# A change to a kernel

A Trainium2 kernel in raw Bass. Each change is traced through the code before it is run; then its result is given, and at the end why.

## The inputs

From the reference program:

~~~python
D_MODEL = 1024
BATCH = 1
SEQ = 512
DEPTH = 2
DEC_BATCH = 8
DEC_SEQ = 4
PAST_LEN = 4096
PAGE_SIZE = 128
GDN_HEADS = 4
GDN_DK = 128
GDN_DV = 128
GLA_HEADS = 4
GLA_DK = 64
GLA_DV = 128
GLA_GATE_RANK = 16
GLA_GATE_NORMALIZER = 16.0
SSD_HEADS = 8
SSD_HEADDIM = 64
SSD_GROUPS = 2
SSD_DSTATE = 128
CONV_WIDTH = 4
CHUNK = 64
D_FF = 2816
N_BRANCHES = 3
NORM_EPS = 1e-6
GDN_QK = GDN_HEADS * GDN_DK
GDN_V = GDN_HEADS * GDN_DV
GDN_CONV_DIM = 2 * GDN_QK + GDN_V
GLA_QK = GLA_HEADS * GLA_DK
GLA_V = GLA_HEADS * GLA_DV
SSD_INNER = SSD_HEADS * SSD_HEADDIM
SSD_BC = SSD_GROUPS * SSD_DSTATE
SSD_CONV_DIM = SSD_INNER + 2 * SSD_BC
IN_SIZES = (GDN_CONV_DIM, GDN_V, GDN_HEADS, GDN_HEADS,
            GLA_QK, GLA_QK, GLA_V, GLA_V, GLA_GATE_RANK,
            SSD_INNER, SSD_CONV_DIM, SSD_HEADS,
            N_BRANCHES * D_MODEL)
D_IN = sum(IN_SIZES)
kernel_name = 'hybrid_gdn_gla_ssd_macaron_step'
~~~

The reference program's inputs, by name, type and shape:

~~~text
x_prompt: float32 [1, 512, 1024]
x_sample: float32 [8, 4, 1024]
state_gdn_conv: float32 [2, 8, 3, 1536]
state_gdn: float32 [2, 8, 4, 128, 128]
state_gla: float32 [2, 8, 4, 64, 128]
state_ssd_conv: float32 [2, 8, 3, 1024]
state_ssd: float32 [2, 8, 8, 64, 128]
ffn1_norm_pre: float32 [2, 1024]
ffn1_norm_post: float32 [2, 1024]
ffn1_w_gate: float32 [2, 1024, 2816]
ffn1_w_up: float32 [2, 1024, 2816]
ffn1_w_down: float32 [2, 2816, 1024]
mix_norm_pre: float32 [2, 1024]
mix_norm_post: float32 [2, 1024]
w_in: float32 [2, 1024, 8224]
b_merge: float32 [2, 3, 1024]
gdn_conv_w: float32 [2, 1536, 4]
gdn_A_log: float32 [2, 4]
gdn_dt_bias: float32 [2, 4]
gdn_norm: float32 [2, 128]
gla_gate_up: float32 [2, 16, 256]
gla_gate_bias: float32 [2, 256]
gla_norm: float32 [2, 128]
ssd_conv_w: float32 [2, 1024, 4]
ssd_conv_b: float32 [2, 1024]
ssd_A_log: float32 [2, 8]
ssd_dt_bias: float32 [2, 8]
ssd_D: float32 [2, 8]
ssd_norm: float32 [2, 512]
w_br_gdn: float32 [2, 512, 1024]
w_br_gla: float32 [2, 512, 1024]
w_br_ssd: float32 [2, 512, 1024]
w_out: float32 [2, 1024, 1024]
ffn2_norm_pre: float32 [2, 1024]
ffn2_norm_post: float32 [2, 1024]
ffn2_w_gate: float32 [2, 1024, 2816]
ffn2_w_up: float32 [2, 1024, 2816]
ffn2_w_down: float32 [2, 2816, 1024]
~~~

## The kernel

This version passes the check below. Parts that the changes do not touch are left out, as marked.

~~~python
from contextlib import ExitStack
import concourse.bass as bass
import numpy as np
from concourse import mybir
P = 128
D_MODEL, DEPTH, D_FF = 1024, 2, 2816
SEQ, DEC_BATCH, DEC_SEQ = 512, 8, 4
# ... lines 8 to 13 stand in the diff
C = 128
CHUNKS = SEQ // C
STEPS = CHUNKS + 1
HEADS = 4
SSD_HEADS = 8
GDN_SCALE, GLA_SCALE = 128 ** -0.5, 64 ** -0.5
GLA_NORMALIZER = 16.0
CONV = 4
LEVELS, SAMPLE_LEVELS = 7, 2
GQ, GK, GV, GZ = 0, 4, 8, 12
LQ, LK, LV, LG = 16, 18, 20, 24
SZ, SX, SB, SC = 28, 32, 36, 38
# ... lines 26 to 40 left out
UPS, DOWNS = 2 * KF, 3 * KD
FFN_BLOCKS = UPS + DOWNS
B_FFN1, B_PROJ = 0, FFN_BLOCKS
B_MERGE = B_PROJ + 4 + 40
B_OUT = B_MERGE + 6 * KD
B_FFN2 = B_OUT + KD
BLOCKS = B_FFN2 + FFN_BLOCKS
RAW, SPLIT = 4, 2
DOWN_K = (8, 8, 6)
# ... lines 50 to 52 left out
MULT, ADD, SUB, MIN, MAX = ALU.mult, ALU.add, ALU.subtract, ALU.min, ALU.max
# ... lines 54 to 60 left out
        self.layer, self.n, self.states, self.levels = layer, n, states, levels
# ... lines 62 to 77 left out
FIRST = 0
# ... lines 79 to 84 left out
def trunk(nc, io):
    ctx = ExitStack()
    with ctx:
        base = -(-nc.sbuf_base // 64) * 64
        def at(name, offset, shape, dt=F32):
            return nc.alloc_sbuf_tensor_at(name, shape, dt, offset=base + offset)
        def sem(name):
            return ctx.enter_context(nc.semaphore(name))
        TB = T * 4
# ... lines 94 to 100 left out
        RING = place[0]
        raw = put("raw", [P, RAW, KD, P])
        wh = put("wh", [P, SPLIT, KD, P], F32R)
        wl = put("wl", [P, SPLIT, KD, P], F32R)
        cst = put("cst", [P, NCONST])
        prm = put("prm", [P, NPRM])
        rstd = put("rstd", [P, T])
        RSTD_POST = place[0]
        rstd_post = put("rstd_post", [P, T])
        nega = put("nega", [P, 1])
        cw = put("cw", [P, 16])
        cb = put("cb", [P, 4])
        bm = put("bm", [P, 6])
        R = place[0]
        assert base + R + 68 * TB <= nc.sbuf_usable_end, (base + R + 68 * TB, nc.sbuf_usable_end)
        def row(name, r, shape, dt=F32, more=0):
# ... lines 117 to 122 stand in the diff
        sil, prod = row("sil", 60, [P, 2, T]), row("prod", 62, [P, 2, T])
        proj = row("proj", 16, [P, TILES, T])
        PADW = 3 + SEQ + DEC_BATCH * (3 + DEC_SEQ)
        CW = PADW - 3
        pad = row("pad", 60, [P, 4, PADW])
        cacc = row("cacc", 57, [P, 2, PADW])
        cs_in = row("cs_in", 65, [P, CONV_TILES, DEC_BATCH, 3])
        cs_p = row("cs_p", 66, [P, CONV_TILES, 3])
        cs_s = row("cs_s", 66, [P, CONV_TILES, DEC_BATCH, 3], more=256)
        assert 4 * 4 * PADW <= 5 * TB and 2 * 4 * PADW <= 3 * TB
        sp, se, sl = (row(s, 16 + SX + i, [P, T]) for i, s in enumerate(("sp", "se", "sl")))
        cm = at("cm", RSTD_POST, [P, T])
# ... lines 135 to 145 left out
        gla_sample = dict(
            {n: at(f"t_{n}", RING + 17408 + 1024 * i, [P, 256]) for i, n in enumerate("gk a kt".split())},
            vt=at("t_vt", RING + 26624, [P, 512]),
            **{n: at(f"t_{n}", RING + 28672 + 256 * i, [P, 2 * SAMPLE]) for i, n in enumerate("bt eb er qs qe kd ks".split())},
            dl=at("t_dl", RING + 30464, [P, SAMPLE_LEVELS, 2 * SAMPLE]),
            att=at("t_att", RING + 30976, [P, HEADS * SAMPLE]),
            rc=at("t_rc", R + 58 * TB, [P, SAMPLE]), vc=at("t_vc", R + 58 * TB + 128, [P, 4 * SAMPLE]),
# ... lines 153 to 155 left out
        gla_prompt = dict(
            dl=at("l_dl", F0, [P, LEVELS, 256]),
# ... lines 158 to 160 left out
            rc=at("l_rc", R + 58 * TB, [P, P]))
# ... lines 162 to 172 left out
        nsq = row("nsq", 0, [P, 4, T])
        nrs = [row(f"nrs{i}", r, [P, 4, T]) for i, r in enumerate((12, 4, 20))]
        nt = [row(f"nt{i}", r, [P, 4, T]) for i, r in enumerate((8, 8, 16))]
        oh = [row(f"oh{i}", 16 + r, [P, 4, T], F32R) for i, r in enumerate((GV, LG, SX))]
        ol = [row(f"ol{i}", 16 + r, [P, 4, T], F32R) for i, r in enumerate((GZ, SB, SZ))]
        mh, ml = row("mh", 16 + GQ, [P, KD, T], F32R), row("ml", 16 + LQ, [P, KD, T], F32R)
        sg, mt_, mac = row("sg", 60, [P, 2, T]), row("mt", 62, [P, 1, T]), row("mac", 63, [P, 2, T])
        ps = ctx.enter_context(nc.psum_tensor("ps", [P, 8, 512], F32))
        ident, tri, rev = (cst[:, a:a + P] for a in (IDENT, TRI, REV))
        ones = cst[:, ONES:ONES + P]
        epsc = cst[:, EPSC:EPSC + 1]
        def pair(slot):
# ... lines 185 to 190 stand in the diff
        raw_full = [sem(f"raw_full{i}") for i in range(RAW)]
        hi_done, lo_done = sem("hi_done"), sem("lo_done")
        blk_done = sem("blk_done")
        sq_ready, sum_ready, ln_ready, rstd_ready = (sem(s) for s in ("sq_ready", "sum_ready", "ln_ready", "rstd_ready"))
        x_tmp, x_done = sem("x_tmp"), sem("x_done")
        hf_ready, hh_ready, hl_ready = sem("hf_ready"), sem("hh_ready"), sem("hl_ready")
# ... lines 197 to 212 stand in the diff
        st_in = [sem(f"st_in{b}") for b in range(3)]
        st_prompt, st_out = sem("st_prompt"), sem("st_out")
        n_ = {s: sem("o_" + s) for s in ("yz", "sq", "ss", "ln", "rs", "t", "tz", "hi", "lo")}
        sg_done, mac_tmp, mac_done, mh_done, ml_done, bm_ready = (
            sem(s) for s in ("sg_done", "mac_tmp", "mac_done", "mh_done", "ml_done", "bm_ready"))
        saved = sem("saved")
        def value(eng, v):
            eng.compute_val(v)
            eng.wait_ge(started, 1)
            return v
        def further(eng, v):
            eng.compute_val(v)
            eng.wait_ge(loaded, 32)
            return v
        block = ctx.enter_context(nc.Block())
        @block.sync
        def _(sp_):
            sp_.dma_start(cst[:], io["cst"]).then_inc(loaded, 16)
            sp_.dma_start(x[:], io["x"].rearrange("p (k t) -> p k t", k=KD)).then_inc(loaded, 16)
            def blocks(layer, first, i, nks, source):
                for j, nk in enumerate(nks):
                    sp_.wait_ge(lo_done, value(sp_, layer * BLOCKS + i * len(nks) + (first + j + 1)))
                    sp_.dma_start(raw[:, j % RAW, 0:nk, :], source(j)).then_inc(raw_full[j % RAW], 16)
            def tiles(name, index):
                return io[name][bass.ds(index, 1)].rearrange("a p (k m) -> p (a k) m", m=P)
            def ffn(layer, which, first):
# ... lines 239 to 241 left out
                k0 = np.cumsum((0,) + DOWN_K)
# ... lines 243 to 246 left out
            def save_prompt_states(layer):
                for name, cols, live in (("gdn", 512, gs), ("gla", 256, ls), ("ssd", 512, ss_)):
                    sp_.dma_start(io["out_p_" + name][bass.ds(layer, 1)].rearrange("a p n -> (a p) n"), live[:, 0:cols]).then_inc(st_prompt, 16)
# ... lines 250 to 272 left out
                       lambda j: tiles("narrow", layer)[:, 2 * j:2 * j + 2, :])
# ... lines 274 to 292 left out
        def _(pool):
            def blocks(layer, first, i, nks):
                for j, nk in enumerate(nks):
                    src = raw[:, j % RAW, 0:nk, :].rearrange("p k m -> p (k m)")
# ... lines 297 to 299 left out
                    pool.wait_ge(raw_full[j % RAW], value(pool, layer * (BLOCKS // RAW * 16) + i * (turns * 16) + 16 * ((first + j) // RAW + 1)))
                    pool.wait_ge(blk_done, further(pool, layer * BLOCKS + i * len(nks) + (first + j + 1)))
                    pool.tensor_scalar(hi, src, 1.0, 1.0, MULT, MULT).then_inc(hi_done, 1)
                    pool.wait_ge(hi_done, value(pool, layer * BLOCKS + i * len(nks) + (first + j + 1)))
                    pool.tensor_tensor(lo, src, hi.bitcast(F32), SUB).then_inc(lo_done, 1)
# ... lines 305 to 320 left out
        def _(pe):
            pe.wait_ge(loaded, 32)
            def products(j, slot, ks, moving, start, stop, ready=None):
                for n, k in enumerate(ks):
                    if ready:
                        ready(n)
                    mh_, ml_ = moving(n)
                    a, b = start and n == 0, stop and n == len(ks) - 1
                    halves_of = [(ps[:, 2 * slot + h, 0:HALF], slice(h * HALF, (h + 1) * HALF)) for h in range(2)]
                    for out, c in halves_of:
                        pe.matmul(out, wh[:, j % SPLIT, k, :], mh_[:, c], start=a, stop=False)
                    for out, c in halves_of:
                        pe.matmul(out, wh[:, j % SPLIT, k, :], ml_[:, c], start=False, stop=False)
                    for out, c in halves_of:
                        last = pe.matmul(out, wl[:, j % SPLIT, k, :], mh_[:, c], start=False, stop=b)
                return last
# ... lines 337 to 342 stand in the diff
                return ready
            def h_tiles(k):
                return hh[:, k, :], hl[:, k, :]
            def add_squares(src, start=False, stop=False):
                for h in range(2):
                    last = pe.matmul(ps[:, 6 + h, 0:HALF], ones, src[:, h * HALF:(h + 1) * HALF],
                                     start=start, stop=stop, skip_group_check=True)
                return last
            def eps_first():
                for h in range(2):
                    pe.matmul(ps[:, 6 + h, 0:HALF], ones, cst[:, EPSROW:EPSROW + 1].to_broadcast([P, HALF]),
                              start=True, stop=False, skip_group_check=True)
            def pre_stats(layer, stage):
                for k in range(KD):
                    pe.wait_ge(sq_ready, value(pe, layer * (6 * KD) + (stage * KD + k + 1)))
                    if k == 0:
# ... lines 359 to 374 stand in the diff
                            pe.wait_ge(sq_ready, value(pe, layer * (6 * KD) + i * 4 + (stage * KD + m)))
                            add_squares(sq[:, m - 1, :])
                    pe.wait_ge(sq_ready, value(pe, layer * (6 * KD) + i * 4 + (stage * KD + 4)))
                    add_squares(sq[:, 3, :], stop=True).then_inc(sum_ready, 1)
                turn(FIRST)
                with pe.Fori(1, 2) as i:
                    turn(i)
            def ffn(layer, which, first):
# ... lines 383 to 391 stand in the diff
                def ready(k):
# ... lines 393 to 400 stand in the diff
                    cst[:, TRI_S:TRI_S + 32], cst[:, REV_S:REV_S + 32])
                pe.wait_ge(both["cc"], value(pe, step.once + 1))
                pe.transpose(ps[0:n, 2, 0:P], cc[:, 0:n], ident).then_inc(both["tmp"], 1)
                yield
                pe.wait_ge(both["tm"], value(pe, step.once + 1))
# ... lines 406 to 408 left out
                pe.wait_ge(g_["sq"], value(pe, step.once + 1))
# ... lines 410 to 419 left out
            def gdn(step):
# ... lines 421 to 429 left out
                pe.wait_ge(g_["qk"], value(pe, o + 1))
# ... lines 431 to 443 left out
                def through_state(bank, h, src):
                    c = slice(h * n, (h + 1) * n)
                    return pe.matmul(ps[:, bank, c], s_of(h, 0), src[:, c], start=(h == 0), stop=(bank == 3),
                                     skip_group_check=True)
# ... lines 448 to 545 left out
            def gla(step):
# ... lines 547 to 594 left out
                for h in range(HEADS):
                    r = slice(64 * (h % 2), 64 * (h % 2) + 64)
                    g = h // 2
                    for b in range(step.states):
                        s_b = ls[r, g * P:(g + 1) * P] if step.prompt else gla_states[r, b // 2, b % 2, g * P:(g + 1) * P]
                        pe.matmul(ps[:, 4 + h % 2, g * n + b * w_:g * n + (b + 1) * w_], s_b,
                                  L["qe"][r, g * n + b * w_:g * n + (b + 1) * w_], start=(b == 0), stop=False,
                                  skip_group_check=True)
# ... lines 603 to 627 left out
            def ssd(step):
# ... lines 629 to 657 left out
                for h in range(SSD_HEADS):
                    r = slice(64 * (h % 2), 64 * (h % 2) + 64)
                    t = h // 2
                    for b in range(step.states):
                        s_b = ss_[:, h * 64:(h + 1) * 64] if step.prompt else ssd_states[:, b, h * 64:(h + 1) * 64]
                        pe.matmul(ps[r, 6, t * n + b * w_:t * n + (b + 1) * w_], s_b,
                                  S["ce"][:, h * n + b * w_:h * n + (b + 1) * w_], start=(b == 0), stop=False,
                                  skip_group_check=True)
# ... lines 666 to 708 left out
            with pe.Fori(0, DEPTH) as layer:
                ffn(layer, 0, B_FFN1)
                pre_stats(layer, 2)
                for j in range(4):
                    product(layer, B_PROJ, 0, j, 4, 0, 2, lambda k: h_tiles(2 * j + k), j == 0, j == 3,
                            ready=lambda k: h_split(layer, 1)(2 * j + k))
# ... lines 715 to 727 left out
                pe.wait_ge(n_["ln"], value(pe, layer * 3 + 3))
                def merge(i):
                    for u in range(6):
                        pe.wait_ge(sg_done, value(pe, layer * 24 + i * 6 + (u + 1)))
                        product(layer, B_MERGE, i, 2 * u, 12, 2 * u % 4, 6, h_tiles, True, False,
                                ready=h_split(layer, 2) if i is FIRST and u == 0 else None)
                        pe.wait_ge(mac_done, value(pe, layer * 24 + i * 6 + (u + 1)))
                        pe.wait_ge(lo_done, value(pe, layer * BLOCKS + i * 12 + (B_MERGE + 2 * u + 2 + RAW)))
                        if i is FIRST and u == 0:
                            h_split(layer, 2)(KD - 1)
                        if i is FIRST and u < 2:
                            pe.wait_ge(n_["lo"], value(pe, layer * 3 + (u + 2)))
                        products(2 * u + 1, 2 * u % 4, (0, 1), lambda n: h_tiles(6 + n), False, True)
                        products(2 * u + 1, (2 * u + 1) % 4, range(2, 6), lambda k, u=u: (oh[u % 3][:, k, :], ol[u % 3][:, k, :]),
                                 True, True).then_inc(blk_done, 1)
                merge(FIRST)
                with pe.Fori(1, KD // 2) as i:
                    merge(i)
                def ready(k):
                    if k in (0, KD - 1):
# ... lines 748 to 754 stand in the diff
            act.wait_ge(loaded, 32)
            def rsqrt_stats(layer, stage, out):
                act.preload_act_table_set(LN_EXP)
                act.wait_ge(sum_ready, value(act, layer * SUMS[-1] + SUMS[stage]))
                act.activation(halves(out[:, :]), ps[:, 6:8, 0:HALF], ACT.Ln, scale=1.0 / D_MODEL).then_inc(ln_ready, 1)
                act.wait_ge(ln_ready, value(act, layer * 6 + (stage + 1)))
                act.activation(out[:, :], out[:, :], ACT.Exp, scale=-0.5).then_inc(rstd_ready, 1)
# ... lines 762 to 768 stand in the diff
                    act.activation(sq[:, k, :], x[:, k, :], ACT.Square).then_inc(sq_ready, 1)
                rsqrt_stats(layer, stage, rstd)
                split_h(layer, number)
# ... lines 772 to 792 stand in the diff
                return a[:, 0:k * n].rearrange("p (k t) -> p k t", k=k)
            def common(step):
                n, o = step.n, step.once
                act.wait_ge(g_["oc"], value(act, o + 1))
                act.activation(view(sq8, 8, n), proj[:, GQ:GQ + 8, step.cols], ACT.Square).then_inc(g_["sq"], 1)
                act.wait_ge(both["tmp"], value(act, o + 1))
                act.activation(tm[0:n, :], ps[0:n, 2, 0:P], ACT.Copy).then_inc(both["tm"], 1)
                yield
                act.wait_ge(both["cum"], value(act, o + 1))
                act.activation(br[:, 0:n], ps[:, 3, 2 * P:2 * P + n], ACT.Copy).then_inc(both["br"], 1)
                act.activation(gc[0:n, :], ps[0:n, 3, 0:P], ACT.Copy).then_inc(both["gc"], 1)
                act.activation(rg[0:n, ROW_A:ROW_A + 4], ps[0:n, 3, P + ROW_A:P + ROW_A + 4], ACT.Exp)
                act.activation(rg[0:n, ROW_DT:ROW_DT + 8], ps[0:n, 3, P + ROW_DT:P + ROW_DT + 8], ACT.Exp).then_inc(both["rg"], 1)
# ... lines 806 to 808 left out
                act.activation(rs8[:, 0:8 * n].rearrange("p (b c) -> p b c", c=w), ps[:, 0:8 * n // w, 0:w], ACT.Ln,
                               bias=epsc).then_inc(g_["ln"], 1)
                act.wait_ge(g_["ln"], value(act, o + 1))
                act.activation(rs8[:, 0:8 * n], rs8[:, 0:8 * n], ACT.Exp, scale=-0.5).then_inc(g_["rs"], 1)
                yield
            def gdn(step):
                n, o = step.n, step.once
                act.wait_ge(g_["bc"], value(act, o + 1))
                act.activation(eg[:, 0:4 * n], ps[:, 2, 0:4 * n], ACT.Exp).then_inc(g_["eg"], 1)
                yield
                act.wait_ge(g_["d"], value(act, o + 1))
                act.activation(dd[0:n, 0:4 * n], dd[0:n, 0:4 * n], ACT.Exp).then_inc(g_["dx"], 1)
                yield
                yield
                def turned():
                    act.wait_ge(g_["rtt"], value(act, o + 1))
                    act.activation(rr[0:n, :], ps[0:n, 3 if step.prompt else 2, :], ACT.Copy).then_inc(g_["r"], 1)
                act.wait_ge(g_["xtt"], value(act, o + 1))
                act.activation(xx[0:n, 0:4 * n], ps[0:n, 0, 0:4 * n], ACT.Copy).then_inc(g_["xi"], 1)
                yield
                for l in range(step.levels - 1):
                    act.wait_ge(g_["p"], value(act, step.solve + l + 1))
                    act.activation(pp[0:n, 0:4 * n], ps[0:n, 0, 0:4 * n], ACT.Copy).then_inc(g_["pc"], 1)
# ... lines 832 to 841 left out
                act.activation(uu[0:n, :], ps[0:n, 1, :], ACT.Copy).then_inc(g_["u"], 1)
# ... lines 843 to 847 left out
                act.activation(proj[:, GV:GV + 4, step.cols], view(out, 4, n), ACT.Copy).then_inc(g_["oc"], 1)
                yield
                if not step.prompt:
                    for h in range(HEADS):
                        yield
# ... lines 853 to 862 stand in the diff
                act.activation(L["eb"][:, 0:2 * n], ps[:, 5, 0:2 * n], ACT.Exp)
                act.activation(L["er"][:, 0:2 * n], ps[:, 5, 2 * n:4 * n], ACT.Exp).then_inc(l_["bt"], 1)
                yield
                act.wait_ge(l_["vtp"], value(act, o + 1))
                act.activation(L["vt"][0:n, :], ps[0:n, 4, :], ACT.Copy).then_inc(l_["vt"], 1)
                yield
                act.wait_ge(l_["kdp"], value(act, o + 1))
                act.activation(L["kt"][0:n, :], ps[0:n, 5, 0:256], ACT.Copy).then_inc(l_["kt"], 1)
                act.wait_ge(l_["dl"], value(act, o + 1))
                d = L["dl"][:, 0:step.levels, 0:2 * n]
                act.activation(d, d, ACT.Abs).then_inc(l_["d1"], 1)
                yield
                act.wait_ge(l_["d1"], value(act, o + 1))
                act.activation(d, d, ACT.Exp, scale=-1.0).then_inc(l_["d2"], 1)
# ... lines 877 to 884 left out
                last.then_inc(l_["oc"], 1)
# ... lines 886 to 888 left out
            def ssd(step):
# ... lines 890 to 893 left out
                act.activation(view(S["xbc"], 8, n), proj[:, SX:SX + 8, step.cols], ACT.Copy).then_inc(s_["st"], 1)
                act.wait_ge(s_["bc"], value(act, o + 1))
                act.activation(S["ea"][:, 0:8 * n].rearrange("p (b c) -> p b c", b=2), ps[:, 6:8, 0:4 * n], ACT.Exp).then_inc(s_["ea"], 1)
                yield
                act.wait_ge(s_["d"], value(act, o + 1))
                act.activation(S["dd"][0:n, 0:8 * n], S["dd"][0:n, 0:8 * n], ACT.Exp).then_inc(s_["dx"], 1)
# ... lines 900 to 904 left out
            def branch_norms(layer):
                def squares(number, b):
# ... lines 907 to 910 left out
                    src = proj[:, (GV, LV, SX)[b]:(GV, LV, SX)[b] + 4, :]
# ... lines 912 to 919 left out
                def exp(number, b):
# ... lines 921 to 923 left out
                def high(number, b):
                    act.wait_ge(n_["tz"], value(act, layer * 3 + (number + 1)))
                    act.activation(oh[b][:, :, :], nt[number][:, :, :], ACT.Copy).then_inc(n_["hi"], 1)
# ... lines 927 to 938 left out
            def project(layer):
# ... lines 940 to 943 left out
                def conv_group(i, first, tile, number):
                    def silu(j):
# ... lines 946 to 949 left out
                        act.activation(proj[:, t, SEQ:T].rearrange("p k (b s) -> p (k b) s", s=DEC_SEQ),
                                       by_batch(cacc[:, j % 2, 3 + SEQ:PADW])[:, :, 0:DEC_SEQ],
                                       ACT.Silu, bias=cb[:, j:j + 1]).then_inc(csil_done, 1)
                    for j in range(4):
# ... lines 954 to 960 left out
                        act.activation(s[:, :, 3:], b[:, SEQ - HALF:HALF].rearrange("p (b s) -> p b s", s=DEC_SEQ),
                                       ACT.Copy).then_inc(evict_done, 1)
# ... lines 963 to 965 left out
                def direct_group(i, first, tile, func):
                    for j in range(4):
                        block_in(i, first, j)
                        act.activation(proj[:, bass.ds(i * 4 + (tile + j), 1), :].rearrange("p k (a t) -> p (k a) t", a=2),
                                       pair(j), func).then_inc(evict_done, 1)
                act.wait_ge(blk_done, value(act, layer * BLOCKS + (B_PROJ + 4 + SPLIT)))
                act.activation(halves(proj[:, SMALL, :]), pair(0), ACT.Copy).then_inc(small_done, 1)
                act.wait_ge(cs_loaded, value(act, layer * 16 + 16))
                act.wait_ge(pad_zero, further(act, layer + 1))
                with act.Fori(0, 3) as i:
                    conv_group(i, 0, GQ, 0)
                with act.Fori(0, 2) as i:
                    direct_group(i, 3, LQ, ACT.Copy)
                narrow_columns(layer)
                with act.Fori(0, 2) as i:
                    conv_group(i, 5, SX, 12)
                for group, tile in ((7, GZ), (8, LG), (9, SZ)):
                    direct_group(0, group, tile, ACT.Silu)
# ... lines 984 to 994 stand in the diff
                ffn(layer, 0, B_FFN1)
                act.wait_ge(prm_in, value(act, layer * 16 + 16))
                pre_norm(layer, 2, 1)
                act.wait_ge(hl_ready, value(act, layer * (4 * KD) + 2 * KD))
                act.dma_start(cs_in[:, :, :, :].rearrange("p t b c -> p (t b c)"),
                              io["in_conv"][bass.ds(layer, 1)].rearrange("a p n -> (a p) n")).then_inc(cs_loaded, 16)
                project(layer)
                act.preload_act_table_set(LN_EXP)
                with act.Fori(0, CHUNKS) as c:
# ... lines 1004 to 1008 left out
                with act.Fori(0, KD // 2) as i:
                    for u in range(6):
                        if u == 0:
                            act.wait_ge(bm_ready, value(act, layer * 4 + i + 1))
                        act.wait_ge(blk_done, further(act, layer * BLOCKS + i * 12 + (B_MERGE + 2 * u + 2 + SPLIT)))
                        act.wait_ge(mac_done, further(act, layer * 24 + i * 6 + (u + 1)))
                        act.activation(halves(sg[:, u % 2, :]), pair(2 * u % 4), ACT.Sigmoid,
                                       bias=bm[:, u % 3 * 2 + u // 3:u % 3 * 2 + u // 3 + 1]).then_inc(sg_done, 1)
                        if u % 3 == 2:
                            act.wait_ge(mac_done, value(act, layer * 24 + i * 6 + (u + 3)))
                            act.activation(mh[:, bass.ds(i * 2 + u // 3, 1), :].rearrange("p k t -> p (k t)"),
                                           mac[:, u // 3, :], ACT.Copy).then_inc(mh_done, 1)
                reduce_out(layer, 3, B_OUT, 1)
# ... lines 1022 to 1041 stand in the diff
                    if k:
                        low(layer, number, k - 1)
                low(layer, number, KD - 1)
            def pre_norm(layer, stage, number, wcol):
                dve.wait_ge(rstd_ready, value(dve, layer * 6 + (stage + 1)))
                dve.wait_ge(x_done, further(dve, layer * (3 * KD) + (stage // 2 * KD + 1)))
                split_in(layer, number, wcol)
            def post_norm(layer, stage, wcol, scale):
                q = stage // 2
                dve.wait_ge(rstd_ready, value(dve, layer * 6 + (stage + 1)))
# ... lines 1052 to 1054 left out
                for k in range(KD):
                    dve.wait_ge(x_tmp, value(dve, layer * (3 * KD) + (q * KD + k + 1)))
                    dve.scalar_tensor_tensor(out=x[:, k, :], in0=f[:, k, :], scalar=scale, in1=x[:, k, :],
                                             op0=MULT, op1=ADD).then_inc(x_done, 1)
            def ffn(layer, which, first, wpre, wpost):
                pre_norm(layer, 4 * which, 3 * which, wpre)
# ... lines 1061 to 1074 stand in the diff
                    c0 = layer * CONV_TILES + i * 4 + number
                    dve.wait_ge(csil_done, value(dve, c0 + 2))
                    dve.tensor_copy(cw[:, :], prm[:, bass.ds(i * 16 + (CONVW + 4 * number), 16)])
                    dve.tensor_copy(cb[:, :], prm[:, bass.ds(i * 4 + (CONVB + number), 4)]).then_inc(cw_ready, 1)
                    dve.wait_ge(cw_ready, value(dve, layer * 5 + i + (number // 4 + 1)))
                    for j in range(4):
                        dve.wait_ge(evict_done, value(dve, layer * 40 + i * 4 + (4 * first + j + 5)))
# ... lines 1082 to 1097 left out
                with dve.Fori(0, 3) as i:
                    conv_group(i, 0, 0)
                narrow_columns(layer)
                with dve.Fori(0, 2) as i:
                    conv_group(i, 5, 12)
            def narrow_columns(layer):
                dve.wait_ge(small_done, value(dve, layer + 1))
                dve.wait_ge(narrow["alog"], further(dve, layer + 1))
# ... lines 1106 to 1112 stand in the diff
                dve.wait_ge(narrow["sp"], value(dve, layer * 2 + 2))
                dve.tensor_copy(cm[96:128, :], sp[64:96, :]).then_inc(narrow["dt"], 1)
                dve.wait_ge(narrow["beta"], value(dve, layer + 1))
                dve.wait_ge(narrow["dt"], further(dve, layer + 1))
            def view(a, k):
                return a.rearrange("p (k t) -> p k t", k=k)
# ... lines 1119 to 1126 left out
            def common(step):
                n, o = step.n, step.once
                dve.wait_ge(g_["oc"], value(dve, o + 1))
# ... lines 1130 to 1140 left out
            def gdn(step):
# ... lines 1142 to 1145 left out
                dve.scalar_tensor_tensor(out=view(qn[:, 0:w], 4), in0=proj[:, GQ:GQ + 4, step.cols], scalar=GDN_SCALE,
                                         in1=view(rs8[:, 0:w], 4), op0=MULT, op1=MULT).then_inc(g_["qk"], 1)
                dve.wait_ge(g_["bc"], value(dve, o + 1))
                dve.wait_ge(g_["eg"], further(dve, o + 1))
                dve.wait_ge(g_["qk"], further(dve, o + 1))
# ... lines 1151 to 1165 left out
                dve.tensor_tensor(att[0:n, 0:w], ps[0:n, 1, 0:w], dd[0:n, 0:w], MULT).then_inc(g_["at"], 1)
# ... lines 1167 to 1211 left out
                else:
# ... lines 1213 to 1219 left out
                    def add(h):
                        dve.wait_ge(g_["su"], value(dve, step.update + h + 1))
                        dve.wait_ge(g_["sm"], further(dve, step.layer * HEADS + h + 1))
# ... lines 1223 to 1226 left out
                    for h in range(HEADS):
# ... lines 1228 to 1232 left out
                        dve.tensor_tensor(s, s, each(eg[:, h * n + 3:(h + 1) * n:4], P), MULT).then_inc(g_["sm"], 1)
# ... lines 1234 to 1236 left out
            def gla(step):
# ... lines 1238 to 1240 left out
                dve.wait_ge(l_["oc"], value(dve, o + 1))
                dve.wait_ge(l_["s"], further(dve, o + 1))
                if not step.prompt:
                    dve.wait_ge(s_["s"], further(dve, o + 1))
                dve.tensor_copy(L["rc"][96:128, 0:n], proj[96:128, SMALL, step.cols]).then_inc(l_["rc"], 1)
                dve.tensor_copy(view(L["vc"][:, 0:4 * n], 4), proj[:, LV:LV + 4, step.cols]).then_inc(l_["vc"], 1)
                dve.memset(L["att"][0:n, 0:4 * n], 0.0)
                dve.wait_ge(l_["z"], value(dve, o + 1))
                dve.tensor_tensor(L["z"][0:n, :], ps[0:n, 4, 0:256], prm[0:n, GLAB:GLAB + 256], ADD).then_inc(l_["zt"], 1)
# ... lines 1250 to 1256 stand in the diff
                dve.tensor_scalar(L["gk"][0:n, :], L["gk"][0:n, :], 1.0 / GLA_NORMALIZER, None, MULT).then_inc(l_["gk"], 1)
                yield
                dve.wait_ge(l_["bt"], value(dve, o + 1))
                dve.wait_ge(l_["qk"], further(dve, o + 1))
                dve.tensor_tensor(L["qe"][:, 0:w], L["qs"][:, 0:w], L["eb"][:, 0:w], MULT)
                dve.tensor_tensor(L["kd"][:, 0:w], L["ks"][:, 0:w], L["er"][:, 0:w], MULT).then_inc(l_["qe"], 1)
# ... lines 1263 to 1268 left out
                    last = dve.tensor_tensor(by_block(L["dl"][:, l, 0:w], m), b,
                                             b[:, :, m:m + 1].to_broadcast([P, w // (2 * m), 2 * m]), SUB)
                last.then_inc(l_["dl"], 1)
                yield
                dve.wait_ge(l_["d2"], value(dve, o + 1))
# ... lines 1274 to 1278 left out
                last.then_inc(l_["ml"], 1)
                yield
                for l in range(step.levels + 1):
                    dve.wait_ge(l_["at"], value(dve, step.score + l + 1))
                    if l:
                        dve.wait_ge(l_["cp"], further(dve, step.score + l))
# ... lines 1285 to 1288 left out
                    last.then_inc(l_["cp"], 1)
# ... lines 1290 to 1292 left out
                if step.prompt:
                    dve.wait_ge(l_["su"], value(dve, step.update + 1))
# ... lines 1295 to 1315 left out
                        dve.tensor_tensor(vexp[0:n, :, :], over(L["vt"][0:n, h * P:(h + 1) * P], 8),
                                          each(cst[0:n, BMASK:BMASK + 8], P), MULT).then_inc(l_["ve"], 1)
                        s = heads_states(h)
                        decay = L["eb"][r, g * n + 3:(g + 1) * n:4].rearrange("p (t e o) -> p t e o", e=2, o=1)
                        dve.tensor_tensor(s, s, decay.to_broadcast([64, 4, 2, P]), MULT).then_inc(l_["sm"], 1)
# ... lines 1321 to 1415 left out
            with dve.Fori(0, DEPTH) as layer:
# ... lines 1417 to 1434 left out
                with dve.Fori(0, KD // 2) as i:
# ... lines 1436 to 1439 left out
                    for u in range(6):
# ... lines 1441 to 1444 left out
                        dst = mac[:, k, :] if r == 0 else mt_[:, 0, :]
# ... lines 1446 to 1485 left out
    out["narrow"] = tiles(small)
# ... lines 1487 to 1567 left out
~~~

## The check

Each version is built for the chip and then run in the instruction-level simulator with its race detector on. The run must end, and the outputs must be finite and agree with the reference within bounds. A version can fail by a data race, a semaphore race, a deadlock, NaN or inf, wrong values, a read of memory that it has not written, or a refusal by the build. The simulator fills memory that was never written with NaN and refuses most reads of bytes that still belong to an earlier tile.

## Change 1, to the kernel above

~~~diff
--- before.py
+++ after.py
@@ -8,6 +8,9 @@
 SAMPLE = DEC_BATCH * DEC_SEQ
 T = SEQ + SAMPLE
 HALF = T // 2
+NEAR = 90
+FAR = HALF - NEAR
+WIDE = HALF + NEAR
 KD = D_MODEL // P
 KF = D_FF // P
 EPS = 1e-6
@@ -117,6 +120,7 @@
             return at(name, R + r * TB + more, shape, dt)
         hh, hl = row("hh", 0, [P, KD, T], F32R), row("hl", 8, [P, KD, T], F32R)
         ah, al = row("ah", 16, [P, KF, T], F32R), row("al", 38, [P, KF, T], F32R)
+        hx, ax = row("hx", 0, [P, KD, 2 * T], F32R), row("ax", 16, [P, KF, 2 * T], F32R)
         f = row("f", 60, [P, KD, T])
         hf = row("hf", 60, [P, KD, T])
         sq = row("sq", 0, [P, KD, T])
@@ -185,6 +189,22 @@
             return ps[:, 2 * slot:2 * slot + 2, 0:HALF]
         def halves(ap):
             return ap.rearrange("p (a t) -> p a t", a=2)
+        def high_of(flat):
+            return flat[:, 0:2 * WIDE].rearrange("p (a t) -> p a t", a=2)[:, :, NEAR:WIDE]
+        def near_of(flat):
+            return flat[:, 0:2 * WIDE].rearrange("p (a t) -> p a t", a=2)[:, :, 0:NEAR]
+        def far_of(flat):
+            return flat[:, 2 * WIDE:2 * T].rearrange("p (a t) -> p a t", a=2)
+        def join(eng, slot, dst):
+            flat = ps[:, :, :].rearrange("p b c -> p (b c)")
+            near = ps[:, 3 * slot:3 * slot + 2, 0:2 * NEAR].rearrange("p a (e t) -> p a t e", e=2)
+            eng.reduce_sum(dst[:, :, 0:NEAR], near, axis=mybir.AxisListType.X)
+            for h in range(2):
+                a = (3 * slot + h) * 512 + 2 * NEAR
+                apart = (3 * slot + 2) * 512 + h * FAR - a
+                both_ = flat[:, a:a + 2 * apart].rearrange("p (e t) -> p t e", e=2)[:, 0:FAR, :]
+                last = eng.reduce_sum(dst[:, h, NEAR:HALF], both_, axis=mybir.AxisListType.X)
+            return last
         started = sem("started")
         loaded = sem("loaded")
         prm_in = sem("prm_in")
@@ -197,16 +217,17 @@
         sil_done, prod_done = sem("sil_done"), sem("prod_done")
         ah_done, al_done = sem("ah_done"), sem("al_done")
         out_done = sem("out_done")
+        gate_whole, up_whole = sem("gate_whole"), sem("up_whole")
         evict_done, small_done = sem("evict_done"), sem("small_done")
         pad_zero, tap, conv_done, csil_done = (sem(s) for s in ("pad_zero", "tap", "conv_done", "csil_done"))
         cs_loaded, cs_saved, cw_ready = sem("cs_loaded"), sem("cs_saved"), sem("cw_ready")
-        narrow = {s: sem("n_" + s) for s in ("alog", "z", "abs", "exp", "ln", "sp", "beta", "dt")}
+        narrow = {s: sem("n_" + s) for s in ("alog", "z", "ln", "sp", "beta", "dt")}
         both = {s: sem("r_" + s) for s in "cc tmp tm cum gc rg br".split()}
         g_ = {s: sem("g_" + s) for s in (
             "xx qx xtt bc d dx brb sq ss ln rs qk kk kt eg kg at atb xi kd al p pc q x "
             "tb sk rt rtt r up u o oc su sm s ue").split()}
         l_ = {s: sem("l_" + s) for s in (
-            "rc z zt a1 a2 a3 g1 gk b bt qk qe dl d1 d2 ml at cp vc vtp vt kdp kt o oc ve su sm s").split()}
+            "rc z zt a g1 gk b bt qk qe dl d1 d2 ml at cp vc vtp vt kdp kt o oc ve su sm s").split()}
         s_ = {s: sem("s_" + s) for s in (
             "bc d dx sa st tr ea ce att xd xe bt y yc xe2 su sm s").split()}
         zeroed = sem("zeroed")
@@ -337,6 +358,28 @@
             def product(layer, first, i, j, per, slot, nk, moving, start=True, stop=True, ready=None):
                 pe.wait_ge(lo_done, value(pe, layer * BLOCKS + i * per + (first + j + 1 + RAW)))
                 products(j, slot, range(nk), moving, start, stop, ready).then_inc(blk_done, 1)
+            def wide_product(layer, first, i, j, per, slot, nk, moving, start=True, stop=True, ready=None):
+                pe.wait_ge(lo_done, value(pe, layer * BLOCKS + i * per + (first + j + 1 + RAW)))
+                for k in range(nk):
+                    if ready:
+                        ready(k)
+                    flat, w = moving(k), wh[:, j % SPLIT, k, :]
+                    a, b = start and k == 0, stop and k == nk - 1
+                    def high():
+                        for h in range(2):
+                            pe.matmul(ps[:, 3 * slot + h, 0:WIDE], w, flat[:, h * WIDE:(h + 1) * WIDE], start=a, stop=b,
+                                      skip_group_check=True)
+                        return pe.matmul(ps[:, 3 * slot + 2, 0:2 * FAR], w, flat[:, 2 * WIDE:2 * T], start=a, stop=b,
+                                         skip_group_check=True)
+                    def low():
+                        for h in range(2):
+                            last = pe.matmul(ps[:, 3 * slot + h, NEAR:WIDE], wl[:, j % SPLIT, k, :],
+                                             flat[:, h * WIDE + NEAR:(h + 1) * WIDE], start=False, stop=False,
+                                             skip_group_check=True)
+                        return last
+                    for part in (high, low) if a else (low, high):
+                        last = part()
+                last.then_inc(blk_done, 1)
             def h_split(layer, number):
                 def ready(k):
                     pe.wait_ge(hl_ready, value(pe, layer * (4 * KD) + (number * KD + k + 1)))
@@ -359,16 +402,16 @@
                         eps_first()
                     last = add_squares(sq[:, k, :], stop=(k == KD - 1))
                 last.then_inc(sum_ready, 1)
-            def reduce_out(layer, stage, first, nks, moving, ready):
+            def reduce_out(layer, stage, first, nks, moving, ready, multiply):
                 per = len(nks)
                 k0 = np.cumsum((0,) + tuple(nks))
                 def turn(i):
                     for m in range(4):
                         pe.wait_ge(out_done, value(pe, layer * (3 * KD) + i * 4 + (stage // 2 * KD + m + 1)))
                         for b, nk in enumerate(nks):
-                            product(layer, first, i, per * m + b, 4 * per, m % 2, nk,
-                                    lambda k, b=b: moving(k0[b] + k), b == 0, b == per - 1,
-                                    ready=(lambda k, b=b: ready(k0[b] + k)) if i is FIRST and m == 0 else None)
+                            multiply(layer, first, i, per * m + b, 4 * per, m % 2, nk,
+                                     lambda k, b=b: moving(k0[b] + k), b == 0, b == per - 1,
+                                     ready=(lambda k, b=b: ready(k0[b] + k)) if i is FIRST and m == 0 else None)
                         if i is FIRST and m == 0:
                             eps_first()
                         if m:
@@ -383,9 +426,9 @@
                 pre_stats(layer, 4 * which)
                 def up(i):
                     for j in range(4):
-                        pe.wait_ge(prod_done if j % 2 else sil_done, value(pe, layer * (2 * KF) + i * 2 + (which * KF + j // 2 + 1)))
-                        product(layer, first, i, j, 4, j, KD, h_tiles,
-                                ready=h_split(layer, 3 * which) if i is FIRST and j == 0 else None)
+                        pe.wait_ge(up_whole if j % 2 else gate_whole, value(pe, layer * (2 * KF) + i * 2 + (which * KF + j // 2 + 2)))
+                        wide_product(layer, first, i, j, 4, j % 2, KD, lambda k: hx[:, k, :],
+                                     ready=h_split(layer, 3 * which) if i is FIRST and j == 0 else None)
                 up(FIRST)
                 with pe.Fori(1, KF // 2) as i:
                     up(i)
@@ -393,8 +436,8 @@
                     if k in (0, KF - 2):
                         pe.wait_ge(al_done, value(pe, layer * (2 * KF) + (which * KF + KF - (0 if k else 2))))
                     if k == 0:
-                        pe.wait_ge(sil_done, further(pe, layer * (2 * KF) + (which * KF + KF - 1 + 2)))
-                reduce_out(layer, 4 * which + 1, first + UPS, DOWN_K, lambda k: (ah[:, k, :], al[:, k, :]), ready)
+                        pe.wait_ge(gate_whole, further(pe, layer * (2 * KF) + (which * KF + KF + 2)))
+                reduce_out(layer, 4 * which + 1, first + UPS, DOWN_K, lambda k: ax[:, k, :], ready, wide_product)
             def common(step):
                 n = step.n
                 tri_n, rev_n = (tri, rev) if step.prompt else (
@@ -748,7 +791,7 @@
                         pe.wait_ge(ml_done, value(pe, layer * KD + (KD if k else KD - 1)))
                     if k == 0:
                         pe.wait_ge(sg_done, further(pe, layer * 24 + 25))
-                reduce_out(layer, 3, B_OUT, (KD,), lambda k: (mh[:, k, :], ml[:, k, :]), ready)
+                reduce_out(layer, 3, B_OUT, (KD,), lambda k: (mh[:, k, :], ml[:, k, :]), ready, product)
                 ffn(layer, 1, B_FFN2)
         @block.scalar
         def _(act):
@@ -762,7 +805,8 @@
             def split_h(layer, number):
                 for k in range(KD):
                     act.wait_ge(hf_ready, value(act, layer * (4 * KD) + (number * KD + k + 1)))
-                    act.activation(hh[:, k, :], hf[:, k, :], ACT.Copy).then_inc(hh_ready, 1)
+                    act.activation(high_of(hx[:, k, :]) if number in (0, 3) else halves(hh[:, k, :]), halves(hf[:, k, :]),
+                                   ACT.Copy).then_inc(hh_ready, 1)
             def pre_norm(layer, stage, number):
                 for k in range(KD):
                     act.wait_ge(x_done, value(act, layer * (3 * KD) + ((stage // 2 - 1) * KD + k + 2 if stage else 1)))
@@ -772,21 +816,24 @@
             def reduce_out(layer, stage, first, per):
                 with act.Fori(0, 2) as i:
                     for m in range(4):
-                        act.wait_ge(blk_done, value(act, layer * BLOCKS + i * (4 * per) + (first + per * m + per + SPLIT)))
-                        act.activation(sq[:, m, :].rearrange("p (a t) -> p a t", a=2), pair(m % 2), ACT.Square).then_inc(sq_ready, 1)
-                        act.activation(f[:, bass.ds(i * 4 + m, 1), :].rearrange("p k (a t) -> p (k a) t", a=2),
-                                       pair(m % 2), ACT.Copy).then_inc(out_done, 1)
+                        if stage == 3:
+                            act.wait_ge(blk_done, value(act, layer * BLOCKS + i * (4 * per) + (first + per * m + per + SPLIT)))
+                        else:
+                            act.wait_ge(out_done, value(act, layer * (3 * KD) + i * 4 + (stage // 2 * KD + m + 1 + SPLIT)))
+                        whole = f[:, bass.ds(i * 4 + m, 1), :].rearrange("p k (a t) -> p (k a) t", a=2)
+                        act.activation(halves(sq[:, m, :]), pair(m % 2) if stage == 3 else whole, ACT.Square).then_inc(sq_ready, 1)
+                        if stage == 3:
+                            act.activation(whole, pair(m % 2), ACT.Copy).then_inc(out_done, 1)
                 rsqrt_stats(layer, stage, rstd_post)
             def ffn(layer, which, first):
                 pre_norm(layer, 4 * which, 3 * which)
                 with act.Fori(0, KF // 2) as i:
                     for j in range(2):
                         n = layer * (2 * KF) + i * 2 + (which * KF + j)
-                        act.wait_ge(blk_done, value(act, layer * BLOCKS + i * 4 + (first + 2 * j + 1 + SPLIT)))
-                        act.wait_ge(prod_done, further(act, n + 1))
-                        act.activation(halves(sil[:, j, :]), pair(2 * j), ACT.Silu).then_inc(sil_done, 1)
+                        act.wait_ge(gate_whole, value(act, n + 1 + 2))
+                        act.activation(sil[:, j, :], sil[:, j, :], ACT.Silu).then_inc(sil_done, 1)
                         act.wait_ge(prod_done, value(act, n + 3))
-                        act.activation(ah[:, bass.ds(i * 2 + j, 1), :].rearrange("p k t -> p (k t)"), prod[:, j, :],
+                        act.activation(high_of(ax[:, bass.ds(i * 2 + j, 1), :].rearrange("p k t -> p (k t)")), halves(prod[:, j, :]),
                                        ACT.Copy).then_inc(ah_done, 1)
                 reduce_out(layer, 4 * which + 1, first + UPS, 3)
             def view(a, k, n):
@@ -853,10 +900,11 @@
             def gla(step):
                 n, o = step.n, step.once
                 L = gla_prompt if step.prompt else gla_sample
-                for a, (want, done, func, scale, bias) in enumerate((
-                        ("zt", "a1", ACT.Abs, 1.0, 0.0), ("a1", "a2", ACT.Exp, -1.0, 0.0), ("a2", "a3", ACT.Ln, 1.0, 1.0))):
-                    act.wait_ge(l_[want], value(act, o + 1))
-                    act.activation(L["a"][0:n, :], L["z" if a == 0 else "a"][0:n, :], func, scale=scale, bias=bias).then_inc(l_[done], 1)
+                act.wait_ge(l_["zt"], value(act, o + 1))
+                for a, (func, scale, bias) in enumerate(((ACT.Abs, 1.0, 0.0), (ACT.Exp, -1.0, 0.0), (ACT.Ln, 1.0, 1.0))):
+                    if a:
+                        act.wait_ge(l_["a"], value(act, step.layer * (3 * STEPS) + 3 * step.c + a))
+                    act.activation(L["a"][0:n, :], L["a" if a else "z"][0:n, :], func, scale=scale, bias=bias).then_inc(l_["a"], 1)
                 yield
                 act.wait_ge(l_["b"], value(act, o + 1))
                 act.activation(L["bt"][:, 0:2 * n], ps[:, 5, 0:2 * n], ACT.Copy)
@@ -984,11 +1032,12 @@
             def narrow_columns(layer):
                 act.preload_act_table_set(LN_EXP)
                 act.activation(nega[:, :], prm[:, ALOG:ALOG + 1], ACT.Exp).then_inc(narrow["alog"], 1)
-                for want, done, src, dst, func, scale, bias in (
-                        ("z", "abs", sp, se, ACT.Abs, 1.0, 0.0), ("abs", "exp", se, se, ACT.Exp, -1.0, 0.0),
-                        ("exp", "ln", se, sl, ACT.Ln, 1.0, 1.0)):
-                    act.wait_ge(narrow[want], value(act, layer + 1))
-                    act.activation(dst[:, :], src[:, :], func, scale=scale, bias=bias).then_inc(narrow[done], 1)
+                act.wait_ge(narrow["z"], value(act, layer + 1))
+                for a, (src, dst, func, scale, bias) in enumerate(((sp, se, ACT.Abs, 1.0, 0.0), (se, se, ACT.Exp, -1.0, 0.0),
+                                                                   (se, sl, ACT.Ln, 1.0, 1.0))):
+                    if a:
+                        act.wait_ge(narrow["ln"], value(act, layer * 3 + a))
+                    act.activation(dst[:, :], src[:, :], func, scale=scale, bias=bias).then_inc(narrow["ln"], 1)
                 act.wait_ge(narrow["sp"], value(act, layer * 2 + 2))
                 act.activation(cm[32:64, :], sp[32:64, :], ACT.Exp, scale=-1.0).then_inc(narrow["beta"], 1)
             with act.Fori(0, DEPTH) as layer:
@@ -1022,20 +1071,28 @@
                 ffn(layer, 1, B_FFN2)
         @block.vector
         def _(dve):
-            for n, (s, free) in enumerate(((blk_done, SPLIT), (sil_done, 2), (prod_done, 2), (out_done, 2),
+            for n, (s, free) in enumerate(((blk_done, SPLIT), (sil_done, 2), (prod_done, 2), (gate_whole, 2), (out_done, 2),
                                            (evict_done, 4), (csil_done, 2), (sg_done, 2), (mac_done, 2),
                                            (lo_done, RAW), (x_done, 1), (g_["s"], 1), (l_["s"], 1),
                                            (s_["s"], 1), (g_["oc"], 1), (l_["oc"], 1))):
                 dve.memset(cw[:, n:n + 1], 0.0).then_inc(s, free)
             dve.memset(cb[:, 0:1], 0.0).then_inc(s_["yc"], 1)
+            dve.memset(cb[:, 2:3], 0.0).then_inc(up_whole, 2)
             dve.memset(cb[:, 1:2], 0.0).then_inc(started, 1)
             dve.wait_ge(loaded, 32)
             def scale(k, wcol):
                 return dve.scalar_tensor_tensor(out=hf[:, k, :], in0=x[:, k, :], scalar=prm[:, wcol + k:wcol + k + 1],
                                                 in1=rstd[:, :], op0=MULT, op1=MULT)
+            def low_part(flat, whole):
+                high = high_of(flat).bitcast(F32)
+                dve.tensor_tensor(near_of(flat), halves(whole)[:, :, 0:NEAR], high[:, :, 0:NEAR], SUB)
+                return dve.tensor_tensor(far_of(flat), halves(whole)[:, :, NEAR:HALF], high[:, :, NEAR:HALF], SUB)
             def low(layer, number, k):
                 dve.wait_ge(hh_ready, value(dve, layer * (4 * KD) + (number * KD + k + 1)))
-                dve.tensor_tensor(hl[:, k, :], hf[:, k, :], hh[:, k, :].bitcast(F32), SUB).then_inc(hl_ready, 1)
+                if number in (0, 3):
+                    low_part(hx[:, k, :], hf[:, k, :]).then_inc(hl_ready, 1)
+                else:
+                    dve.tensor_tensor(hl[:, k, :], hf[:, k, :], hh[:, k, :].bitcast(F32), SUB).then_inc(hl_ready, 1)
             def split_in(layer, number, wcol):
                 for k in range(KD):
                     scale(k, wcol).then_inc(hf_ready, 1)
@@ -1061,14 +1118,23 @@
                 with dve.Fori(0, KF // 2) as i:
                     for j in range(2):
                         n = layer * (2 * KF) + i * 2 + (which * KF + j)
+                        dve.wait_ge(blk_done, value(dve, layer * BLOCKS + i * 4 + (first + 2 * j + 1 + SPLIT)))
+                        dve.wait_ge(prod_done, further(dve, n + 1))
+                        join(dve, 0, halves(sil[:, j, :])).then_inc(gate_whole, 1)
                         dve.wait_ge(blk_done, value(dve, layer * BLOCKS + i * 4 + (first + 2 * j + 2 + SPLIT)))
+                        dve.wait_ge(prod_done, further(dve, n + 2))
+                        join(dve, 1, pair(3)).then_inc(up_whole, 1)
+                        dve.wait_ge(up_whole, value(dve, n + 1 + 2))
                         dve.wait_ge(sil_done, further(dve, n + 3))
-                        dve.tensor_tensor(halves(prod[:, j, :]), halves(sil[:, j, :]), pair(2 * j + 1), MULT).then_inc(prod_done, 1)
+                        dve.tensor_tensor(halves(prod[:, j, :]), halves(sil[:, j, :]), pair(3), MULT).then_inc(prod_done, 1)
                         dve.wait_ge(prod_done, value(dve, n + 3))
                         dve.wait_ge(ah_done, further(dve, n + 1))
                         m = bass.ds(i * 2 + j, 1)
-                        dve.tensor_tensor(al[:, m, :].rearrange("p k t -> p (k t)"), prod[:, j, :],
-                                          ah[:, m, :].rearrange("p k t -> p (k t)").bitcast(F32), SUB).then_inc(al_done, 1)
+                        low_part(ax[:, m, :].rearrange("p k t -> p (k t)"), prod[:, j, :]).then_inc(al_done, 1)
+                with dve.Fori(0, 2) as i:
+                    for m in range(4):
+                        dve.wait_ge(blk_done, value(dve, layer * BLOCKS + i * 12 + (first + UPS + 3 * m + 3 + SPLIT)))
+                        join(dve, m % 2, f[:, bass.ds(i * 4 + m, 1), :].rearrange("p k (a t) -> p (k a) t", a=2)).then_inc(out_done, 1)
                 post_norm(layer, 4 * which + 1, wpost, 0.5)
             def project(layer):
                 def conv_group(i, first, number):
@@ -1106,7 +1172,7 @@
                 dve.tensor_scalar(nega[:, :], nega[:, :], -1.0, None, MULT)
                 dve.tensor_scalar(sp[:, :], proj[:, SMALL, :], prm[:, SIGN:SIGN + 1], prm[:, SBIAS:SBIAS + 1],
                                   MULT, ADD).then_inc(narrow["z"], 1)
-                dve.wait_ge(narrow["ln"], value(dve, layer + 1))
+                dve.wait_ge(narrow["ln"], value(dve, layer * 3 + 3))
                 dve.scalar_tensor_tensor(out=sp[:, :], in0=sp[:, :], scalar=0.0, in1=sl[:, :], op0=MAX, op1=ADD).then_inc(narrow["sp"], 1)
                 dve.wait_ge(narrow["sp"], value(dve, layer * 2 + 1))
                 dve.tensor_scalar(cm[:, :], sp[:, :], nega[:, 0:1], None, MULT).then_inc(narrow["sp"], 1)
@@ -1250,7 +1316,7 @@
                 dve.tensor_scalar(view(L["qs"][:, 0:w], 2), proj[:, LQ:LQ + 2, step.cols], GLA_SCALE, None, MULT)
                 dve.tensor_copy(view(L["ks"][:, 0:w], 2), proj[:, LK:LK + 2, step.cols]).then_inc(l_["qk"], 1)
                 yield
-                dve.wait_ge(l_["a3"], value(dve, o + 1))
+                dve.wait_ge(l_["a"], value(dve, step.layer * (3 * STEPS) + 3 * step.c + 3))
                 dve.wait_ge(l_["zt"], further(dve, o + 1))
                 dve.scalar_tensor_tensor(out=L["gk"][0:n, :], in0=L["z"][0:n, :], scalar=0.0, in1=L["a"][0:n, :], op0=MIN, op1=SUB).then_inc(l_["g1"], 1)
                 dve.wait_ge(l_["g1"], value(dve, o + 1))
~~~

### Trace

1. The diff in order.
 - Constants: NEAR=90, FAR=182, WIDE=362 (T=544, HALF=272).
 - `hx` (rows 0-15) lies over hh/hl; `ax` (rows 16-59) lies over ah/al.
 - New views are `high_of`, `near_of`, `far_of`; `join` reduces PSUM banks 3*slot to 3*slot+2.
 - Semaphores: gate_whole and up_whole added; narrow abs/exp removed; l_ a1/a2/a3 become a.
 - PE: `wide_product`; `reduce_out` takes `multiply`; `up` uses slots 0 and 1 with new waits.
 - ACT: split_h writes hx; reduce_out squares f in stages 1 and 5; Silu runs in place; the Abs/Exp/Ln chains count on one semaphore.
 - DVE: one more seed in cw plus a memset of cb column 2; low_part; joins for gate, up and down; new waits on ln and a.

2. Layout of one hx row: columns 0:90 low-near of half 0, 90:362 high of half 0, 362:452 low-near of half 1, 452:724 high of half 1, 724:906 and 906:1088 the two far lows. `high_of` takes [:, :, 90:362] at step 362, and near/far fill the rest, so all 1088 columns are written before hl_ready or al_done. The element order agrees with `halves(whole)`.

3. Do the products land correctly? `high` sends flat 0:362 to bank 3s, 362:724 to bank 3s+1 and 724:1088 (364 columns) to bank 3s+2. `low` adds wl times high at columns 90:362. All widths are below 512. For k=0 with start, high runs first, so start clears each bank before low accumulates. On later k, low precedes high, and the last instruction is high, which carries `blk_done`. The Trainium skill's tensor page says matmuls complete in program order, so that increment covers the group. Each start belongs to the only group in its bank. The three terms hi*hi, hi*lo, lo*hi remain.

4. Does `join` address the right pairs? Near pairs column t with 90+t, t<90. Far, slot 0, h=0: a=180, apart=844, slice end 1868, pairing bank 0 column 180+t with bank 2 column t. h=1: a=692, apart=514, pairing bank 1 column 180+t with bank 2 column 182+t. Slot 1: a=1716 and 2228 with the same distances, slice ends 3404 and 3256, below 4096. With t<182, every element read was written. There is one PSUM input and an fp32 output, legal on VectorE also when `pair(3)` is the PSUM destination. The multiply then has sil in SBUF and one PSUM input.

5. Are slots 0 and 1 released safely in `up`? Gate product n waits gate_whole >= n+2 with seed 2, hence n joins done. i=0: j=0 needs 2, j=2 needs 3; i=1, j=0 needs 4; i=10, j=2 needs 23. up_whole has the same numbers. DVE gate join n waits for blk_done of block 2j+1 and prod_done >= n+1, which frees sil[j] from multiply n-2. The up join waits prod_done >= n+2, so multiply n-1 has read banks 6-7. up_whole >= n+3 and sil_done >= n+3 then admit multiply n. ACT Silu waits gate_whole >= n+3. No wait in this chain looks ahead, so no cycle appears.

6. Banks 6-7 carry statistics too. Could DVE meet PE or ACT there? Before the first up join, DVE passed rstd_ready, which follows ACT's Ln read and sum_ready. At the end, PE calls `eps_first` after all m=0 blocks; block 2, k=20, waits al_done 22, and al_done follows the last multiply. That orders the banks.

7. Down path. First PE wait: al_done 20 and gate_whole KF+2=24, so slot 0 is empty; k=20 waits al_done 22, so slot 1 is empty before m=1. DVE join m waits blk_done first+UPS+3m+3+2 (+12 for i=1), the end of its three blocks. PE product m waits out_done for m-1 joins, freeing slot m%2. ACT waits out_done 8q+m+3, exactly join m with the seed. The last, i=1, m=3, is 8q+10. Stage 3 keeps ACT increments; stages 1 and 5 have DVE ones. Can they mix? ACT reached stage 3 after waiting for all DVE joins, and DVE's stage 5 joins follow the stage 3 rstd_ready. The increments stay ordered.

8. Aliases. f rows 60-67 overlap sil and prod, and DVE now writes f. Its first join follows blk_done of down m=0, hence al_done 22, hence ah_done and sil_done for the last tiles. sil over hf: the first gate block needed every hl_ready, after every hh_ready, so ACT has finished reading hf. sq rows 0-7 lie under hx: ACT writes high parts only after its own Ln followed sum_ready. In the down path, sq writes follow the blk_done of down blocks, after all hx reads. sq[m] reuse at i=1 follows a PE block issued after `add_squares(sq[:, 3, :])`. ax rows 38-59 are now partly written by ACT, but only after products that followed hl_ready and the whole preceding phase. post_norm reads f after rstd_ready, which follows all out_done; its first loop is left out.

9. Hazards within DVE: `join` and `low_part` attach the increment to the last instruction only. They write disjoint ranges, and the skill calls the VectorE queue strict FIFO, so completion of the last covers the earlier ones. Every read-back of sil, `pair(3)` or prod waits on a semaphore.

10. Seeds: the list now has 16 entries, n=0..15, and cw has 16 columns, so the last index fits exactly. cb column 2 exists among four. `started` is incremented after up_whole. The semaphore total drops by two.

11. The chains. narrow ln gives 3 per layer; ACT waits layer*3+1 and +2, DVE +3. l_["a"] gives 3 per step over STEPS=5; waits are layer*15+3c+1, +2, +3. All increments come from ACT, and each self-wait precedes the next write. The definitions of step.c and step.once are left out; if c numbers the steps 0 to 4 the counts agree. Removed a1/a2/a3, abs and exp have no remaining printed user.

12. f32r operands: in `wide_product` every width (362, 364, 272) and offset (0, 90, 362, 452, 724) is even, and outputs to hx/ax are typed F32R as before. Stage 3 still uses `product` with banks 0-3, and the following `up` starts only after pre_stats, which follows x_done and those evictions.

13. Weighing: no fault found. The riskiest new access is DVE writing `pair(3)` in the statistics banks, closed by `rstd_ready` before and by the wait on `al_done` before `eps_first`. The residue is the unseen step.c and the two-bank reduce pattern. The forecast is a pass.

Verdict before the run: it passes the check (chance of passing: 86 in 100).

### Result

The version passed the check. It also gave the right result on a Trainium2 chip.

## Why change 1 passed

A near version failed with a data race:

~~~text
PsumBankConflict: PSUM bank conflict (core 0): PE WRITE(ps) and the earlier DVE READ(ps) both use PSUM bank 0, partitions 0-31, and nothing orders them: the earlier instruction is DVE instruction #234 and engine PE is only synchronized with DVE instructions through #229.
Prior Instruction I-9379 : DVE TensorReduce out=[dt.float32@sil_70_set+634:[[1088, 128], [1, 182]]] in=[dt.float32@ps_set+180:[[4096, 128], [1, 182], [844, 2]]] op=AluOpType.add axis=AxisListType.X 
[cut]
~~~

From that version to this one:

~~~diff
--- before.py
+++ after.py
@@ -437,5 +437,5 @@
                         pe.wait_ge(al_done, value(pe, layer * (2 * KF) + (which * KF + KF - (0 if k else 2))))
                     if k == 0:
-                        pe.wait_ge(sil_done, further(pe, layer * (2 * KF) + (which * KF + KF - 1 + 2)))
+                        pe.wait_ge(gate_whole, further(pe, layer * (2 * KF) + (which * KF + KF + 2)))
                 reduce_out(layer, 4 * which + 1, first + UPS, DOWN_K, lambda k: ax[:, k, :], ready, wide_product)
             def common(step):
~~~

The break comes most easily where the last `up` tile hands banks 0 to 2 to the first down product. `join(dve, 0, halves(sil[:, j, :]))` now empties them on DVE, and Silu no longer reads PSUM. Gate joins are n=0 to 21.

The first down matmul writes bank 0 under slot 0, so join 21 must have finished. `gate_whole` has a seed of 2, so `KF + 2` = 24 requires all 22 joins. The other wait at k=0, `al_done` at 20, reaches only tile 19. The last `up` product waits for `up_whole` at 23, which is up join 20.

The near version waits for `sil_done` at `KF - 1 + 2` = 23, which is 21 Silus. Silu 20 proves gate join 20 and nothing about join 21. Its message names a DVE TensorReduce with input at `ps_set+180` and stride 844, the far reduce of slot 0, h=0. Its output is at offset 634 = 544 + 90, so `sil[:, 1]`. By these offsets and the missing order, this is most likely join 21. PE is synchronized only through #229, and the reduce is #234.

The bank rule comes from the message. The Trainium skill's PSUM page also lets no two engines use one bank and quadrant at once and calls it a hardware error on the chip. The near version on a chip: not run.

The trace in hindsight. The forecast was right. Step 7 decided it: "al_done 20 and gate_whole KF+2=24, so slot 0 is empty" recounts to 22 joins plus the seed of 2. Step 5 supplies the wait numbers 2, 3, 4 and 23, which also hold. Step 13 ranked `pair(3)` as the riskiest access. Its closing lines are sound, though the near version shows the slot 0 handover to be one wait value from failure. Step 11 rested on the left-out definition of step.c, and step 8 left the first loop of `post_norm` unseen. The result settles the doubts about step.c and about the two-bank reduce pattern, both in the simulator and in the chip run.

To carry over. When the read that empties a PSUM bank moves to another engine, recheck every later writer's wait: it, or an earlier wait of the writer's engine, must cover the new reader's last read, and a count on a semaphore of the new reader that has a seed must include the seed. A later consumer's count that stops one tile short leaves the last read unordered, unless another of its waits covers that read.
